# A change to a kernel

A Trainium2 kernel in raw Bass. Each change is traced through the code before it is run; then its result is given, and at the end why.

## The inputs

From the reference program:

~~~python
D_MODEL = 1024
BATCH = 1
SEQ = 256
DEPTH = 1
NSA_HEADS = 8
NSA_KV_GROUPS = 2
NSA_HEADS_PER_GROUP = NSA_HEADS // NSA_KV_GROUPS
NSA_HEAD_DIM = 64
CMP_BLOCK = 32
CMP_STRIDE = 16
CMP_RATIO = CMP_BLOCK // CMP_STRIDE
CMP_HIDDEN = 256
SLC_BLOCK = 64
SLC_TOPK = 16
WINDOW = 512
Q_BLOCK = 128
GLA_HEADS = 4
GLA_KEY_DIM = 64
GLA_VAL_DIM = 128
GLA_RANK = 16
GLA_TAU = 16.0
GLA_CHUNK = 64
MOE_GROUPS = 4
MOE_EXPERTS_PER_GROUP = 8
MOE_N_EXPERTS = MOE_GROUPS * MOE_EXPERTS_PER_GROUP
MOE_TOPK = 2
MOE_D_FF = 512
ROPE_THETA = 10000.0
EPS = 1e-6
NEG_INF = -1e30
FORCED_SCORE = 1e4
NSA_Q_W = NSA_HEADS * NSA_HEAD_DIM
NSA_KV_W = NSA_KV_GROUPS * NSA_HEAD_DIM
GLA_QK_W = GLA_HEADS * GLA_KEY_DIM
GLA_V_W = GLA_HEADS * GLA_VAL_DIM
IN_SPLITS = (NSA_Q_W,) + (NSA_KV_W,) * 6 + (3 * NSA_HEADS, GLA_QK_W, GLA_QK_W, GLA_V_W, GLA_RANK, GLA_V_W, D_MODEL, D_MODEL)
IN_WIDTH = sum(IN_SPLITS)
DEPTH_2 = 2
GRID_W = 64
CTX_LEN = 256
NORM_EPS = 1e-6
HEAD_DIM = 64
A_HEADS = 8
def setup_inputs(seed=0):
    out = dict(first_inputs(seed))
    for name, value in second_inputs(seed + 1).items():
        if name != "x":
            out[name + "_2"] = value
    return out
def setup_inputs(seed=0):
    import zlib
    import numpy as np
    out = dict(_drawn_inputs(seed))
    spreads = {}
    factors = {'cmp_pos_k': 8.0,
     'cmp_b1_k': 8.0,
     'cmp_b2_k': 8.0,
     'cmp_pos_v': 3.959,
     'cmp_b1_v': 8.0,
     'cmp_b2_v': 5.321,
     'gla_norm_g': 3.635,
     'b_grp': 3.368,
     'b_exp': 6.514,
     'g_final': 2.736,
     'ada_b_2': 7.038,
     'norm_g_2': 8.0,
     'a_sink_2': 8.0,
     'b_q_norm_g_2': 8.0,
     'b_w_uq_2': 4.258,
     'b_kv_norm_g_2': 8.0,
     'c_rpb_2': 8.0}
    for name, (base, spread) in spreads.items():
        noise = np.random.default_rng([zlib.crc32(name.encode()), seed]).standard_normal(out[name].shape)
        drawn = base * np.exp(spread * noise) if base else spread * noise
        out[name] = __import__('jax').numpy.asarray(drawn.astype(out[name].dtype))
    for name, factor in factors.items():
        out[name] = (out[name] * factor).astype(out[name].dtype)
    return out
~~~

## The kernel

This version passes the check below. Parts that the changes do not touch are left out, as marked.

~~~python
from collections import namedtuple
from contextlib import ExitStack
import numpy as np
import concourse.bass as bass
from concourse import mybir
from concourse.alu_op_type import AluOpType as ALU
F32 = mybir.dt.float32
F32R = mybir.dt.float32r
I32 = mybir.dt.int32
U32 = mybir.dt.uint32
ACT = mybir.ActivationFunctionType
X = mybir.AxisListType.X
# ... lines 13 to 15 left out
GROUP = 4
# ... lines 17 to 27 left out
Tile = namedtuple("Tile", "v src full n slot")
# ... lines 29 to 41 left out
        self.ps, self.full, self.evac = ps, full, evac
# ... lines 43 to 92 left out
def rows_at(v, n):
    if isinstance(v, tuple):
# ... lines 95 to 107 left out
class Weights:
    def __init__(self, views, sems, source, over):
        self.views, self.sems, self.source, self.over = views, sems, source, over
        self.ring, self.side = None, ""
        self.fours, self.context = None, None
        self.n = [0] * len(views)
        self.tiles, self.order, self.last, self.ahead_of, self.fresh = {}, [], {}, {}, {}
        self.done, self.ends = {}, {}
    def take(self, name):
        ring = self.fours if name[0] in "GUD" else self.context if self.context and name.startswith("ctx/") else self.ring
        key, src, i = (self.side, name), self.source[name.split("/")[-1]], ring.next()
        if isinstance(self.views[i], tuple):
            self.n[i] += 16 * len(self.views[i])
            v, s, at = [], [], 0
            for y in self.views[i]:
                x = y.shape[1] // src.shape[2]
                v.append(shaped(y, (src.shape[0], x, src.shape[2])))
                s.append(src[:, at:at + x, :])
                at += x
            self.tiles[key] = Tile(tuple(v), tuple(s), self.sems[i], self.n[i], i)
        else:
            self.n[i] += 16
            self.tiles[key] = Tile(shaped(self.views[i], src.shape), src, self.sems[i], self.n[i], i)
# ... lines 131 to 153 left out
def build(nc, d, out):
    with ExitStack() as ctx:
        sems = {}
        def sem(name):
            if name not in sems:
                sems[name] = ctx.enter_context(nc.semaphore(name))
            return sems[name]
        def sb(name, shape, dt=F32):
            return ctx.enter_context(nc.sbuf_tensor(name, shape, dt))
        ps = [ctx.enter_context(nc.psum_tensor(f"ps{i}", [128, 512], F32)) for i in range(8)]
# ... lines 164 to 184 left out
        class Region:
            def __init__(self, lo, hi):
                self.at, self.hi = lo, hi
            def __call__(self, name, shape, dt=F32):
# ... lines 189 to 191 left out
                with ExitStack() as s:
                    if self.at:
                        s.enter_context(nc.sbuf_tensor(f"under_{name}", [128, self.at], F32))
# ... lines 195 to 306 left out
        grows = grow[:, :, :].rearrange("p i (m n) -> p i m n", m=2)
        xsm = xs[:, :, :].rearrange("p i (m n) -> p i m n", m=2)
        Q, E, go = la, tmp, q
        rsrow, gateT = cum[:, 0, :], tmp[0:56, 0, :]
        hsum = bT[:, 0, :]
        vcd, cmpT = yn[0:120, 0, :], yn[0:120, 1, 0:256].rearrange("p (i t) -> p i t", i=2)
        ynT, ogT = qT, kT
        grown = bP[:, 0:2, :].rearrange("p a n -> p (a n)")
        kd = [bS[:, i, 0:256].rearrange("p (g a r) -> p g a r", g=2, a=2) for i in range(2)]
        rows = cq[:, :, :].rearrange("p i n -> p (i n)")[:, 0:768].rearrange("p (i h r) -> p i h r", i=2, h=4)
        nsink = rs
        ZT1 = xs[:, :, :].rearrange("p i n -> p (i n)").rearrange("p (k t) -> p k t", k=8)
        A_, V_, G_ = (Steps(None, sem(f"{n}_step")) for n in ("act", "dve", "pool"))
        source = {"sm": d["w_sm"]}
        def quarters(name, src):
            for c in range(4):
                source[f"{name}.{c}"] = src[:, 2 * c:2 * c + 2, :]
        def square(name, w, rows="(p k) n -> p k n"):
            w = w.rearrange(rows, k=8)
            for c in range(2):
                quarters(f"{name}{c}", w[:, :, 512 * c:512 * c + 512])
        for n in ("gqk", "gv", "q", "kv", "gr", "cq", "kva", "qa", "za", "zb"):
            quarters(n, d["w_" + n])
        for x in range(2):
            for c in range(2):
                quarters(f"m{x}{c}", d["w_m"][2 * x + c])
        square("out", d["w_out"])
        square("bo", d["ab_out_w"], "(k p) n -> p k n")
        square("co", d["c_out_w"], "(k p) n -> p k n")
        for j in range(8):
            quarters(f"c{j}", d["w_c"][j])
        for c in range(4):
            if c < 2:
                source[f"kvc.{c}"] = d["w_kvc"][:, 4 * c:4 * c + 4, :]
            source[f"w1k.{c}"] = d["w1k"][:, 4 * c:4 * c + 4, :]
            source[f"w1v.{c}"] = d["w1v"][:, 4 * c:4 * c + 4, :]
            for x in range(2):
                source[f"bias{c}.{x}"] = d["bias"][c // 2][:, 4 * (c % 2) + 2 * x:4 * (c % 2) + 2 * x + 2, :]
        for l in range(2):
            for c in range(6):
                quarters(f"ada{l}{c}", d["w_ada"][l, c])
        for n, rows_ in (("nsa", "(k p) n -> p k n"), ("gla", "(p k) n -> p k n")):
            for c in range(2):
                for x in range(2):
                    source[f"p{n}{c}.{x}"] = d["w_proj_" + n].rearrange(rows_, k=4)[:, 2 * x:2 * x + 2, c * 512:c * 512 + 512]
        for k in range(3):
            source[f"uq.{k}"] = d["b_w_uq"].rearrange("(p k) n -> p k n", k=3)[:, k:k + 1, :]
        for k in range(2):
            source[f"ukv.{k}"] = d["b_w_ukv"].rearrange("(p k) n -> p k n", k=2)[:, k:k + 1, :]
        for x in range(32):
            y, a = x // GROUP, x % GROUP
# ... lines 358 to 364 stand in the diff
        lev0, amask0 = const_o["lev"][0], const_o["amask"][0]
        ring += [rt[:, :, :].rearrange("p a b -> p (a b)"), cst[:, lev0:lev0 + SLOT], cst[:, amask0:amask0 + SLOT]]
        EXTRA, EXTRA_FOUR = (28, 29, 30, 31), 32
        CONTEXT, FOURS, ONCE_FOURS = (12, 19, 20, 21), (EXTRA_FOUR, 13, 14, 15), (16, 17, 18, 33, 35)
        EARLY_FOURS = (17, 18)
        TWO_HALVES, GROW, PIECES = 33, 34, 35
        w_full = [sem(f"w{i}") for i in range(len(ring))]
        OTHER = {22 + x: 13 + x for x in range(6)}
        over = {13: (0, 1, 2, 3), 14: (4, 5, 6, 7), 15: (8, 9, 10, 11)}
        over.update({22 + x: (2 + x,) for x in range(6)})
        extra = [Region(EXTRA_AT + x * SLOT, EXTRA_AT + 4 * SLOT)(f"w_{EXTRA[x]}", [128, SLOT]) for x in range(4)]
        extra.append(Region(EXTRA_AT, EXTRA_AT + 4 * SLOT)(f"w_{EXTRA_FOUR}", [128, 4 * SLOT]))
        over[EXTRA_FOUR] = EXTRA
        extra.append((grow[:, :, :].rearrange("p i n -> p (i n)"), bSPT[:, 3:7, :].rearrange("p i n -> p (i n)")))
        extra.append(growc)
        extra.append((vT[:, 4:8, :].rearrange("p k t -> p (k t)"), junk, *(places_[:, i, 16:32, :].rearrange("p e j -> p (e j)") for i in range(2)),
                      ckc[:, :, :].rearrange("p i n -> p (i n)"), cqc[:, :, :].rearrange("p i n -> p (i n)")[:, 0:512]))
        W = Weights([x if isinstance(x, tuple) else x[:, :] for x in ring + ring[2:8] + extra], w_full + w_full[13:19] + [sem(f"w{x}") for x in (*EXTRA, EXTRA_FOUR, TWO_HALVES, GROW, PIECES)], source, over)
        W.ring = Ring(*EXTRA[1:], *range(10), EXTRA[0])
        class Split:
            def __init__(self, tag, ab):
                self.names, self.on_pool, self.ab = [], [], ab
                self.whole = sem(f"{tag}_whole")
                self.parts = [sem(f"{tag}_parts{i}") for i in range(NAB)]
                self.used = sem(f"{tag}_used")
                self.n_used = 0
                self.done = {}
                self.at = {}
            def add(self, name, on_pool=False):
                if name not in self.names:
                    self.names.append(name)
                    self.on_pool.append(on_pool)
                    W[name]
                return self.names.index(name)
            def a(self, j):
                return shaped(self.ab[:, j % NAB, 0, :], W[self.names[j]].v.shape)
            def b(self, j):
                return shaped(self.ab[:, j % NAB, 1, :], W[self.names[j]].v.shape)
            def ready(self, e, j):
                e.wait_ge(self.parts[j % NAB], j // NAB + 1)
            def gone(self, j, ins):
                ins.then_inc(self.used, 1)
                self.n_used += 1
                self.done[j] = (self.used, self.n_used)
        S1, S2 = Split("s1", ab0), Split("s2", ab1)
        def act_splits(e, sp, name, more=0):
            upto = min(sp.names.index(name) + 1 + more, len(sp.names))
            for j in range(sp.at.get("act", 0), upto):
                w = W[sp.names[j]]
                if j >= NAB:
                    e.wait_ge(*sp.done[j - NAB])
# ... lines 416 to 477 left out
        def mm(e, out_, pairs, start=True, stop=True):
            for i, (l, r) in enumerate(pairs):
                ins = e.matmul(out_, l, r, start=start and i == 0, stop=stop and i == len(pairs) - 1)
            return ins
# ... lines 482 to 562 left out
        def pe_attend(e, at, ring_, need):
# ... lines 564 to 566 left out
            for step in range(at.n + 4):
# ... lines 568 to 588 left out
                if 0 <= i < at.n:
# ... lines 590 to 593 left out
                    mm(e, t.ps[:, 0:64], [(at.T[:, i % 3, j * 128:(j + 1) * 128], v) for j, v in enumerate(u["v"])]).then_inc(t.full, 1)
        def dve_attend(e, at, steps, bias_ready=None):
            for step in range(at.n + 4):
                yield
                i = step - 1 + at.soon
                if 0 <= i < at.n:
# ... lines 600 to 607 left out
                    elif u["mode"] == "biased":
# ... lines 609 to 621 left out
                    elif u["mode"] == "biased":
# ... lines 623 to 635 left out
        def act_attend(e, at):
            for step in range(at.n + 4):
                yield
                i = step - 1 + at.soon
                if 0 <= i < at.n:
# ... lines 641 to 649 left out
                    else:
                        src = at.S[:, i % 2, 0:nk] if u["mode"] == "masked" else t.ps[:, 0:nk]
                        ins = e.activation(p[:, 0:nk], src, ACT.Exp, bias=m[:, 1:2], scale=sc, accum_out=m[:, 2:3])
                        if u["mode"] == "plain":
                            ins.then_inc(t.evac, 1)
                        elif not at.sink:
# ... lines 656 to 799 left out
        def act_pairs(e, at, more=None):
            for step in range(at.n + 1):
                if step < at.n:
                    m = st[:, step % 4, :]
                    for hp in range(2):
# ... lines 805 to 810 left out
                        src = bS[:, hp, :] if at.masked else t.ps[:, :]
                        ins = e.activation(bP[:, u % 3, :], src, ACT.Exp, bias=m[:, hp:hp + 1], scale=-1.0, accum_out=m[:, 2 + hp:3 + hp])
# ... lines 813 to 961 left out
        def pe_decayed(e, ring):
# ... lines 963 to 995 left out
            for i in range(2):
                t = bank.take(ring, "gla_o")
                free(e, t)
                for hh in range(4):
# ... lines 1000 to 1003 left out
                    ins = mm(e, t.ps[:, v], pairs)
# ... lines 1005 to 1235 left out
        def pe_first(e):
# ... lines 1237 to 1332 left out
            for m in range(2):
# ... lines 1334 to 1338 left out
                for g in range(2):
                    ins = mm(e, t.ps[0:15, g * 64:g * 64 + 64], [(hid[:, m, c, 15 * g:15 * g + 15], w2[:, c, :]) for c in range(2)])
# ... lines 1341 to 1553 left out
        def dve_first(e):
# ... lines 1555 to 1598 left out
            for m, t in enumerate(bank["kvc"]):
# ... lines 1600 to 1606 left out
                for g in range(2):
                    for jp in range(2):
                        p0 = 64 * jp
                        src = bS[p0:p0 + 64, g ^ jp, 0:256].rearrange("p (n s) -> p s n", s=16)
                        for half in range(2):
                            ins = e.tensor_tensor(Bt[p0:p0 + 64, m, 8 * half:8 * half + 8, 15 * g:15 * g + 15], src[:, jp:16:2, half:half + 15],
# ... lines 1613 to 2207 left out
        GROUPS = 32 // GROUP
# ... lines 2209 to 2216 left out
        def pe_route(e, steps):
# ... lines 2218 to 2220 left out
            for i in range(2):
# ... lines 2222 to 2225 left out
                mm(e, t.ps[:, 0:128], [(vT[:, k, i * 128:(i + 1) * 128], wr[k]) for k in range(8)]).then_inc(t.full, 1)
# ... lines 2227 to 2230 left out
            mm(e, t.ps[:, 0:32], [(C("before"), A[:, 0, :])])
            mm(e, t.ps[:, 32:64], [(C("ones"), A[:, 0, :]), (C("before"), A[:, 1, :])])
            mm(e, t.ps[:, 64:96], [(C("ones"), A[:, 0, :]), (C("ones"), A[:, 1, :])]).then_inc(t.full, 1)
# ... lines 2234 to 2269 left out
                chain(e.tensor_tensor(oh, x, top.to_broadcast([128, 2, n]), ALU.is_equal))
                chain(e.tensor_tensor(oh, oh, bc(C("desc")[:, 8 - n:8], 1, 2), ALU.mult))
                chain(e.tensor_reduce(dn[:, :, 0], oh, X, ALU.max))
                chain(e.tensor_tensor(oh, oh, dn.to_broadcast([128, 2, n]), ALU.is_equal))
            chain(e.tensor_reduce(m1[:, :, 0], g4, X, ALU.max))
            e.tensor_tensor(eg, g4, m1.to_broadcast([128, 2, 4]), ALU.subtract).then_inc(lowered, 1)
            first_max(oh4, g4, m1, 4)
            groups = tb_.rearrange("p i (g e) -> p i g e", g=4)
            for i in range(2):
                V_.did(e.tensor_tensor(groups[:, i], e32[:, i], bc(oh4[:, i], 2, 8), ALU.mult))
            V_.after()
            for i in range(2):
                V_.did(e.tensor_reduce(in8[:, i], groups[:, i].rearrange("p g e -> p e g"), X, ALU.add))
            V_.after()
            chain(e.tensor_reduce(ma[:, :, 0], in8, X, ALU.max))
            first_max(oh8, in8, ma, 8)
            chain(e.scalar_tensor_tensor(out=t8, in0=oh8, scalar=NEG, in1=in8, op0=ALU.mult, op1=ALU.add))
            chain(e.tensor_reduce(mb[:, :, 0], t8, X, ALU.max))
            first_max(oh8b, t8, mb, 8)
            e.tensor_tensor(e2, mb, ma, ALU.subtract).then_inc(lowered, 1)
            chain(e.tensor_tensor(t8, oh8, oh8b, ALU.add))
            av = A.rearrange("p i (g e) -> p i g e", g=4)
            e.tensor_tensor(av[:, 0], bc(t8[:, 0], 1, 4), bc(oh4[:, 0], 2, 8), ALU.mult)
            e.tensor_tensor(av[:, 1], bc(t8[:, 1], 1, 4), bc(oh4[:, 1], 2, 8), ALU.mult).then_inc(routing, 1)
            e.wait_ge(route_exp, GROUP_TOP)
            V_.did(e.tensor_reduce(sg[:, :, 0], eg, X, ALU.add))
            e.wait_ge(route_exp, SECOND_TOP)
            chain(e.tensor_scalar(dn, e2, 1.0, None, ALU.add))
            chain(e.tensor_tensor(dn, dn, sg, ALU.mult))
            chain(e.reciprocal(c1, dn))
            chain(e.tensor_tensor(c2, c1, e2, ALU.mult))
            chain(e.tensor_tensor(oh8, oh8, c1.to_broadcast([128, 2, 8]), ALU.mult))
            chain(e.tensor_tensor(oh8b, oh8b, c2.to_broadcast([128, 2, 8]), ALU.mult))
            chain(e.tensor_tensor(oh8, oh8, oh8b, ALU.add))
            cv = comb[:, :, :].rearrange("p i (g e) -> p i g e", g=4)
            e.tensor_tensor(cv[:, 0], bc(oh8[:, 0], 1, 4), bc(oh4[:, 0], 2, 8), ALU.mult)
            e.tensor_tensor(cv[:, 1], bc(oh8[:, 1], 1, 4), bc(oh4[:, 1], 2, 8), ALU.mult).then_inc(routing, 1)
            t = bank["count"][0]
            e.wait_ge(t.full, t.n)
            e.wait_ge(routing, ONEHOT)
            V_.did(e.tensor_reduce(cnt[:, :], t.ps[:, 64:96], X, ALU.max))
            e.scalar_tensor_tensor(out=key[:, :, :], in0=t.ps[:, 0:64].rearrange("p (i e) -> p i e", i=2), scalar=1.0, in1=A,
                                   op0=ALU.add, op1=ALU.mult).then_inc(t.evac, 1)
            V_.after()
            e.tensor_copy(flag[:, :], cnt[0:1, :]).then_inc(routing, 1)
            e.wait_ge(t.evac, t.n)
            dve_places(e, 0)
            some(steps, 4)
        def dve_places(e, x):
            for i in range(2):
                ins = e.tensor_tensor(places_[:, i, x:x + 8, :], bc(C("iota")[:, 0:CAP], 1, 8), bc(key[:, i, x:x + 8], 2, CAP), ALU.is_equal)
# ... lines 2321 to 2326 stand in the diff
            if at <= CTX_LAST:
                return CTX_NORM2 * (at - CTX_FROM) / (CTX_LAST - CTX_FROM)
            return CTX_NORM2 + (CTX_WORK - CTX_NORM2) * (at - CTX_LAST) / (CTX_POINTS - CTX_LAST)
        def pe_sparse(e, steps):
            pace = Pace(steps)
            def gather(p, parts=(0, 4)):
                for k0 in parts:
                    t = sbank.take(MOE, "gather")
                    free(e, t)
                    e.wait_ge(placed, p * GROUP // 8 + 1)
                    e.wait_ge(scaled_h, 2)
                    for k in range(4):
                        ins = mm(e, t.ps[:, k * 128:(k + 1) * 128],
                                 [(xs[:, i, (k0 + k) * 128:(k0 + k + 1) * 128],
                                   places_[:, i, GROUP * p:GROUP * p + GROUP, :].rearrange("p e j -> p (e j)")) for i in range(2)])
                    ins.then_inc(t.full, 1)
            def up(p, n):
                t = sbank.take(MOE, n)
                free(e, t)
                for c in range(4):
                    name = f"{n.upper()}{p}.{c}"
                    if n == "g" and c % 2 == 0:
                        x = sbank["gather"][2 * p + c // 2]
                        e.wait_ge(x.evac, x.n)
                    w = W[name]
                    e.wait_ge(w.full, w.n)
                    for k in range(2):
                        for a in range(GROUP):
                            o = slice(CAP * a, CAP * a + CAP)
                            ins = e.matmul(t.ps[o, :], ve[:, p % 2, 2 * c + k, o], rows_at(w.v, 2 * a + k), start=c + k == 0, stop=c + k == 4)
                    if c < 3:
                        ins.then_inc(up_used, 1)
                        W.release(name, up_used, 6 * p + 3 * (n == "u") + c + 1)
                    else:
                        ins.then_inc(t.full, 1)
                        W.release(name, t.full, t.n)
                    pace.go()
            def put_back(p):
                for x in sbank["weights"][p:p + 1] + sbank["y"][2 * p:2 * p + 2]:
                    e.wait_ge(x.evac, x.n)
                if p == GROUPS - 1:
                    for b in range(4):
                        e.wait_ge(bank.evac[b], bank.n[b])
                    for x in sbank["put"][-4:]:
                        e.wait_ge(x.evac, x.n)
                for i in range(2):
                    for c in range(2):
                        if p < GROUPS - 1:
                            t = sbank.take(MOE, "put")
                            free(e, t)
                            to, done = t.ps, t.full
                        else:
                            to, done = ps[2 * i + c], summed
                        e.matmul(to[:, :], sw[:, p % 2, i * 128:(i + 1) * 128], yk[:, p % 2, c * 512:c * 512 + 512],
                                 start=True, stop=True).then_inc(done, 1)
            def weights(p):
                t = sbank.take(MOE, "weights")
                free(e, t)
                e.wait_ge(weighed, p + 1)
                for i in range(2):
                    ins = e.transpose(t.ps[:, i * 128:(i + 1) * 128], gwt[:, p % 2, i].rearrange("p e j -> p (e j)"), ident)
                ins.then_inc(t.full, 1)
            def down(p):
                x = sbank["turn"][p]
                e.wait_ge(x.evac, x.n)
# ... lines 2392 to 2407 stand in the diff
                        ins.then_inc(down_used, 1)
                        W.release(f"D{p}.{f}", down_used, 3 * p + f + 1)
                    else:
                        W.release(f"D{p}.{f}", t.full, t.n)
                    if p + f == 0:
                        pe_last_quarter(e, "cq", 416)
                    pace.go()
            def pe_idle_last(e, n):
                b = MOE.banks[MOE.at % len(MOE.banks)]
                t = Use(ps[b], sbank.full[b], sbank.evac[b], sbank.n[b] + 1)
                free(e, t)
                pe_idle(e, t, n, LEV)
            def turn(p):
                t, x = sbank.take(MOE, "turn"), sbank["u"][p]
                free(e, t)
                e.wait_ge(x.evac, x.n)
                for f in range(4):
                    ins = e.transpose(t.ps[:, f * 128:(f + 1) * 128], hp_[p % 2][:, f * 128:(f + 1) * 128], ident)
                ins.then_inc(t.full, 1)
            gather(0)
            for p in range(GROUPS):
                up(p, "g")
                if p > 0:
                    put_back(p - 1)
                up(p, "u")
                weights(p)
                if p < GROUPS - 1:
                    gather(p + 1, (0,))
                turn(p)
                if p < GROUPS - 1:
                    gather(p + 1, (4,))
                down(p)
            pace.rest()
            put_back(GROUPS - 1)
        def act_sparse(e, steps):
            pace = Pace(steps)
            for p in range(GROUPS):
                for _ in range(4):
                    pace.follow()
                t = sbank["g"][p]
                e.wait_ge(t.full, t.n)
                if p > 0:
                    x = sbank["u"][p - 1]
                    e.wait_ge(x.evac, x.n)
                e.activation(sl, t.ps[:, :], ACT.Silu).then_inc(t.evac, 1)
                for _ in range(4):
                    pace.follow()
                t = sbank["turn"][p]
                e.wait_ge(t.full, t.n)
                if p >= 2:
                    x = sbank["y"][2 * (p - 2) + 1]
# ... lines 2459 to 2472 left out
        def dve_sparse(e, steps):
# ... lines 2474 to 2495 left out
            for p in range(GROUPS):
# ... lines 2497 to 2518 left out
                if p < GROUPS - 1:
                    gathered(p + 1)
                for _ in range(4):
                    pace.follow()
            pace.rest()
        def pool_sparse(e, steps):
            pace = Pace(steps)
            e.wait_ge(routing, COMBINED)
            for p in range(GROUPS):
                e.wait_ge(placed, p * GROUP // 8 + 1)
                if p >= 2:
                    x = sbank["weights"][p - 2]
                    e.wait_ge(x.full, x.n)
                e.tensor_tensor(gwt[:, p % 2], places_[:, :, GROUP * p:GROUP * p + GROUP, :],
                                bc(comb[:, :, GROUP * p:GROUP * p + GROUP], 3, CAP), ALU.mult).then_inc(weighed, 1)
                for _ in range(12):
                    pace.follow()
            pace.rest()
        dbank = Banks(ps, [None] * 4 + [sem(f"moe_full{i}") for i in range(4)], [None] * 4 + [sem(f"moe_evac{i}") for i in range(4)])
        DENSE = Ring(4, 5, 6, 7)
        d_silu, d_h, d_down = sem("many_silu"), sem("many_h"), sem("many_down")
        combT = bP[0:32, 0, 0:256]
        cb = bP[:, 1, :].rearrange("p (a t) -> p a t", a=2)
        dsl = bP[:, 2, :].rearrange("p (a t) -> p a t", a=2)
        dhT = places_[:, :, :, :].rearrange("p i e j -> p (i e j)").rearrange("p (a f t) -> p a f t", a=2, f=4)
        def pe_dense(e, steps):
            def up(x):
                t = dbank.take(DENSE, "cb")
                free(e, t)
                if x == 0:
                    g = dbank["combT"][0]
                    e.wait_ge(g.evac, g.n)
                e.matmul(t.ps[:, 0:256], ident[0:32, x:x + 1].to_broadcast([32, 128]), combT, start=True, stop=True).then_inc(t.full, 1)
                for c in range(4):
                    for n in "gu":
                        W[f"{n}{x}.{c}"]
                for f in range(4):
                    t = dbank.take(DENSE, "f")
                    free(e, t)
                    for n, o in (("g", 0), ("u", 256)):
                        for k in range(8):
                            w = W[f"{n}{x}.{k // 2}"]
                            if f == 0 and k % 2 == 0:
                                e.wait_ge(w.full, w.n)
                            ins = e.matmul(t.ps[:, o:o + 256], w.v[:, k % 2, f * 128:(f + 1) * 128], vT[:, k, :], start=k == 0, stop=k == 7)
                    ins.then_inc(t.full, 1)
                for c in range(4):
                    for n in "gu":
                        W.release(f"{n}{x}.{c}", t.full, t.n)
            def down(x):
                e.wait_ge(d_h, 4 * x + 4)
                for f in range(4):
                    w = W[f"d{x}.{f}"]
# ... lines 2572 to 2578 stand in the diff
                if x < 31:
                    ins.then_inc(d_down, 1)
                for f in range(4):
                    W.release(f"d{x}.{f}", *((d_down, x + 1) if x < 31 else (summed, 4)))
            for k in ahead:
                if W.tiles[k].slot in (*ONCE_FOURS, GROW):
                    e.wait_ge(W.tiles[k].full, W.tiles[k].n)
            pe_last_quarter(e, "cq", 416)
            e.wait_ge(scaled_h, 2)
            for i in range(2):
                for k0 in (0, 4):
                    t = dbank.take(DENSE, "rows")
                    free(e, t)
                    for k in range(4):
                        ins = e.transpose(t.ps[:, k * 128:(k + 1) * 128], turned_rows(i)[:, k0 + k, :], ident)
                    ins.then_inc(t.full, 1)
            for t in dbank["rows"]:
                e.wait_ge(t.evac, t.n)
            Pace(steps).rest()
            for b in range(4):
                e.wait_ge(bank.evac[b], bank.n[b])
            t = dbank.take(DENSE, "combT")
            e.wait_ge(routing, COMBINED)
            for i in range(2):
                ins = e.transpose(t.ps[0:32, i * 128:(i + 1) * 128], comb[:, i, :], ident)
            ins.then_inc(t.full, 1)
            for x in range(32):
                up(x)
                down(x)
        def act_dense(e, steps):
            act_evac(e, "ctx/cq", [cqc[:, i, :] for i in range(2)])
            Pace(steps).rest()
            t = dbank["combT"][0]
            e.wait_ge(t.full, t.n)
            e.activation(combT, t.ps[0:32, 0:256], ACT.Copy).then_inc(t.evac, 1)
            for x in range(32):
                t = dbank["cb"][x]
                e.wait_ge(t.full, t.n)
                if x >= 2:
                    e.wait_ge(d_h, 4 * x - 4)
                e.activation(cb[:, x % 2, :], t.ps[:, 0:256], ACT.Copy).then_inc(t.evac, 1)
                for f in range(4):
                    n, t = 4 * x + f, dbank["f"][4 * x + f]
                    e.wait_ge(t.full, t.n)
                    if n >= 2:
                        e.wait_ge(d_h, n - 1)
                    e.activation(dsl[:, f % 2, :], t.ps[:, 0:256], ACT.Silu).then_inc(d_silu, 1)
        def dve_dense(e, steps):
            for n, t in enumerate(dbank["rows"]):
                i, k0 = n // 2, n % 2 * 4
                e.wait_ge(t.full, t.n)
# ... lines 2630 to 2632 left out
            for x in range(32):
# ... lines 2634 to 2637 left out
                for f in range(4):
                    t, o = dbank["f"][4 * x + f], dhT[:, x % 2, f, :]
# ... lines 2640 to 2800 left out
        last_half, last_sq = sem("last_half"), sem("last_sq")
        def act_last_squares(e, c):
            for i in range(2):
                o = slice(c * 512, c * 512 + 512)
                if c == 0:
                    e.wait_ge(last_half, i + 1)
# ... lines 2807 to 2890 left out
        def dve_residual(e, name, c, n0):
            for i in range(2):
                t, o = bank[name][i], h[:, i, c * 512:c * 512 + 512]
                V_.after()
                if n0 == 2 and 0 < 2 * c + i < 3:
                    e.wait_ge(last_half, 2 * c + i)
# ... lines 2897 to 2904 left out
                elif n0 == 2:
                    ins.then_inc(last_half, 1)
# ... lines 2907 to 2915 left out
        def dve_second(e):
# ... lines 2917 to 3045 left out
            for c in range(2):
                dve_lin(e, S2, f"co{c}")
                dve_residual(e, f"co{c}", c, 2)
                if c == 0:
                    all_emptied(e, "grown1")
                    e.wait_ge(last_half, 2)
# ... lines 3052 to 3077 left out
            def lower_bo1(step):
                if step == 3:
                    rest_splits(e, "pool", S2, "bo0.1")
            pool_pairs(e, LAT, lower_bo1)
            e.wait_ge(*use("lat_s"))
            for c in range(2):
                out_lower(e, ZT, c, c + 1, o_lower)
            rest_splits(e, "pool", S2, "bo1.3")
            pool_rsqrt(e, 0, 2, (res_sq, 2))
            for i in range(2):
                pool_norm(e, i, UA, UB)
            e.wait_ge(lower, 12)
            e.memset(Bm[:, :, 256:512], 0.0).then_inc(bias_zero, 1)
            e.wait_ge(bias_zero, 1)
            def bias(p):
                j, i = p // 2, p % 2
                name = f"bias{j // 2}.{j % 2}"
                w = W[name]
                e.wait_ge(w.full, w.n)
                if p >= 2:
                    e.wait_ge(*NEAR.top(2 * p - 3))
                e.tensor_tensor(Bm[:, 2 * i:2 * i + 2, 0:256].rearrange("p h (r k) -> p h r k", k=64), bc(bc(C("colmask"), 1, 4), 1, 2),
                                w.v[:, :, 256 * i:256 * i + 256].rearrange("p h (r k) -> p h r k", k=64), ALU.subtract).then_inc(bias_set, 1)
                W.release(name, bias_set, 2 * j + 2)
            def ahead_one(step):
                if step == 0:
                    bias(0)
                if step < 15:
                    bias(step + 1)
                if step in (8, 12):
                    out_lower(e, ZT1, (step - 8) // 4, 5 + (step - 8) // 4, o_lower)
            pool_pairs(e, NEAR, ahead_one)
            out_lower(e, ZT1, 2, 7, o_lower)
            for i in range(2):
                e.wait_ge(last_sq, 3 + i)
                G_.did(e.tensor_scalar(ss[:, i:i + 1], ss[:, i:i + 1], ss[:, 2 + i:3 + i], EPS, ALU.add, ALU.add))
                G_.after()
                e.tensor_tensor(rs[:, i:i + 1], ss[:, i:i + 1], nhalf[:, 0:1], ALU.pow).then_inc(rooted, 1)
        def fetch(e, k):
            side, name = k
            w = W.tiles[k]
            for q in W.ahead_of[k]:
                e.wait_ge(*(W.done.get((side, q[1])) or W.done["", q[1]]))
            if w.slot in EARLY_FOURS:
                e.wait_ge(*use("ogT"))
            elif w.slot in (*CONTEXT, GROW) and W.fresh[k]:
                e.wait_ge(*W.done["", "pgla1.1"])
            elif w.slot == TWO_HALVES:
                e.wait_ge(*use("mxT"))
            elif w.slot == PIECES:
                e.wait_ge(*use("router"))
# ... lines 3129 to 3135 stand in the diff
                e.dma_start(w.v, w.src).then_inc(w.full, 16)
        def sp_first(e):
            e.dma_start(cst[:, 0:first_n], d["const"][:, 0:first_n]).then_inc(load_x, 16)
            e.dma_start(h[:, 0:2, :], d["x"].rearrange("o (t p) d -> p (o t) d", p=128)).then_inc(load_x, 16)
            e.dma_start(sml[:, 0:first_s], d["small"][:, 0:first_s]).then_inc(load0, 16)
            e.dma_start(post[:, :], d["pos"]).then_inc(load0, 16)
            for k in W.order[0:9]:
                fetch(e, k)
            e.dma_start(cst[:, first_n:amask0], d["const"][:, first_n:amask0]).then_inc(load1, 16)
            e.dma_start(sml[:, first_s:], d["small"][:, first_s:]).then_inc(load1, 16)
            e.dma_start(h[:, 2:4, :], d["ctx"].rearrange("o (t p) d -> p (o t) d", p=128)).then_inc(load1, 16)
            soon = [k for k in ahead if W.tiles[k].slot in EARLY_FOURS]
            for k in W.order[9:n_first]:
                if k[1] == "pgla1.0":
                    for q in soon:
                        fetch(e, q)
                fetch(e, k)
            by_slot = {W.tiles[k].slot: k for k in ahead}
            for x in (*FOURS[0:2], TWO_HALVES, FOURS[2], 16, PIECES, FOURS[3], GROW):
                fetch(e, by_slot[x])
        def sp_experts(e, side):
            for k in W.order:
                if k[0] == side and k not in ahead:
                    fetch(e, k)
            for k in second[0:8]:
                p = W.ends[side][W.tiles[k].slot]
                w = W.tiles[k]
                e.wait_ge(*(W.done.get((side, p[1])) or W.done["", p[1]]))
                e.dma_start(w.v, w.src).then_inc(w.full, 16)
            p = W.ends[side][CONTEXT[3]]
            e.wait_ge(*(W.done.get((side, p[1])) or W.done["", p[1]]))
            e.dma_start(cst[:, amask0:], d["const"][:, amask0:]).then_inc(load1, 16)
        def sp_second(e):
            for k in second[8:]:
                fetch(e, k)
            for i in range(2):
                e.wait_ge(out_ready, i + 1)
                e.dma_start(out.rearrange("o (t p) d -> p (o t) d", p=128)[:, i, :], xs[:, i, :]).then_inc(s_out, 16)
            e.wait_ge(s_out, 32)
        def counts():
            return (list(bank.n), {n: list(v) for n, v in bank.named.items()}, halves.n, A_.n, V_.n, G_.n, [r.at for r in (ALL, FOUR, MOE)])
        def back_to(c):
            bank.n, bank.named, halves.n, A_.n, V_.n, G_.n = list(c[0]), {n: list(v) for n, v in c[1].items()}, *c[2:6]
            for r, at in zip((ALL, FOUR, MOE), c[6]):
                r.at = at
        def experts(e, few, many, planned=False):
            e.wait_ge(routing, FLAGGED)
            v = e.value_load(flag[:, :])
            c = counts()
            with e.If(v < CAP + 1):
                W.enter("few")
# ... lines 3187 to 3218 left out
        def _(e):
# ... lines 3220 to 3223 left out
            W.fours = Fours(FOURS, (*FOURS[0:3], PIECES, 17, 18, 16, TWO_HALVES, FOURS[3]))
# ... lines 3225 to 3258 left out
def constants():
# ... lines 3260 to 3299 left out
    return np.concatenate([np.asarray(o[n], f).reshape(128, w) for n, w in CONST], 1)
def tiles(w, k, *cols):
    w = w.reshape(128, k, w.shape[1])
    return np.ascontiguousarray(np.concatenate([w[:, :, c] for c in cols], 2))
def kernel(**inputs):
# ... lines 3305 to 3314 left out
    def kmaj(v, k):
        return v.reshape(128, k)
    def tmaj(v, k):
        return v.reshape(k, 128).T
    def rep(v):
        return np.broadcast_to(v.reshape(1, -1), (128, v.size))
    def pairs(pos):
        return pos.reshape(16, 128).T
    def half(s, n):
        return slice(s.start + n * 64, s.start + n * 64 + 64)
    wr = np.concatenate([a["w_grp"][0], a["w_exp"][0]], 1).reshape(128, 288)
    wa2 = np.zeros((128, 256), f)
    wa2[0:16] = a["gla_w_a2"][0]
    small = {
        "gmix": kmaj(a["g_mix"][0], 8), "gffn": kmaj(a["g_ffn"][0], 8), "gfin": kmaj(a["g_final"], 8),
        "ng0": kmaj(a["norm_g_2"][0], 8), "ng1": kmaj(a["norm_g_2"][1], 8), "fin2": kmaj(a["final_g_2"], 8),
        "qng": kmaj(a["b_q_norm_g_2"][0], 3), "kvng": kmaj(a["b_kv_norm_g_2"][0], 2),
        "glang": kmaj(a["gla_norm_g"][0], 4), "b1k": tmaj(a["cmp_b1_k"][0], 2), "b1v": tmaj(a["cmp_b1_v"][0], 2),
        "glaba": tmaj(a["gla_b_a"][0], 2),
        "cc": np.stack([kmaj(a["c_2"][0], 8), kmaj(a["c_ctx_2"], 8)], 2).reshape(128, 16),
        "adab": a["ada_b_2"].reshape(2, 3, 128, 8).transpose(2, 0, 1, 3).reshape(128, 48),
        "posk": pairs(a["cmp_pos_k"][0]), "posv": pairs(a["cmp_pos_v"][0]),
        "w2k": a["cmp_w2_k"][0].reshape(2, 128, 64).transpose(1, 0, 2).reshape(128, 128),
        "w2v": a["cmp_w2_v"][0].reshape(2, 128, 64).transpose(1, 0, 2).reshape(128, 128),
        "wr": wr, "wa2": wa2, "b2k": rep(a["cmp_b2_k"][0]), "b2v": rep(a["cmp_b2_v"][0]),
        "brout": np.concatenate([rep(a["b_grp"][0]), rep(a["b_exp"][0])], 1), "sink": rep(a["a_sink_2"][0]),
    }
    pos = a["positions"][0]
    ends = np.zeros(128, np.int64)
    ends[0:15] = 16 * np.arange(15) + 31
    t = np.arange(256)
    dr = t[None, :] // 64 - t[:, None] // 64 + 7
    dc = np.clip(t[None, :] % 64 - t[:, None] % 64 + 15, 0, 30)
    bias = a["c_rpb_2"][0][:, dr, dc].reshape(2, 8, 2, 128, 256).transpose(0, 3, 1, 2, 4).reshape(2, 128, 8, 512)
    def pos_tile(w):
        return np.ascontiguousarray(w.reshape(16, 128, 256).transpose(1, 0, 2))
    def by_fours(w):
        return w.reshape(8, 4, 128, 4, 2, 512).transpose(0, 3, 2, 1, 4, 5).reshape(8, 4, 128, 8, 512)
    ada = a["ada_w_2"].reshape(2, 128, 8, 3, 128, 8).transpose(0, 3, 5, 1, 2, 4)
    ada = ada.reshape(2, 6, 4, 128, 8, 128).transpose(0, 1, 3, 4, 2, 5).reshape(2, 6, 128, 8, 512)
    send = {
        "const": constants(),
        "small": np.concatenate([np.asarray(small[n]).reshape(128, w) for n, w in SMALL], 1),
        "pos": np.stack([pos[0:128], pos[128:256], pos[ends]], 1),
        "x": a["x"], "ctx": a["ctx_2"],
        "w_gqk": tiles(w_in, 8, col[8], col[9]), "w_sm": tiles(np.concatenate([w_in, np.zeros((1024, 16), f)], 1), 8, col[11], slice(c[15], c[15] + 16), col[7]),
        "w_gv": tiles(w_in, 8, col[10]), "w_q": tiles(w_in, 8, col[0]),
        "w_kv": tiles(w_in, 8, col[3], col[5], col[4], col[6]),
        "w_kvc": tiles(w_in, 8, *[half(col[m], g) for m in (1, 2) for g in range(2)]),
        "w1k": pos_tile(a["cmp_w1_k"][0]), "w1v": pos_tile(a["cmp_w1_v"][0]),
        "w_gr": tiles(w_in, 8, col[12]),
# ... lines 3366 to 3372 stand in the diff
        "w_za": tiles(ab, 8, slice(768, 1280)), "w_zb": tiles(ab, 8, slice(1952, 2464)),
        "w_cq": tiles(ab, 8, slice(1280, 1664), slice(1920, 1952)),
        "b_w_uq": a["b_w_uq_2"][0], "b_w_ukv": a["b_w_ukv_2"][0], "ab_out_w": a["ab_out_w_2"][0],
        "w_c": np.stack([tiles(cin, 8, slice(512 * j, 512 * j + 512)) for j in range(8)]),
        "bias": np.ascontiguousarray(bias), "c_out_w": a["c_out_w_2"][0],
    }
    nc = _bacc.Bacc("TRN2", target_bir_lowering=False, num_devices=1, dynamic_dma_scratch_size=64)
    arrays, d = {}, {}
    for name, v in send.items():
        v = np.ascontiguousarray(v)
        arrays[f"in_{name}"] = v
        d[name] = nc.dram_tensor(f"in_{name}", v.shape, _mybir.dt.from_np(v.dtype), kind="ExternalInput").ap()
    out = nc.dram_tensor("out_0", (1, 256, 1024), _mybir.dt.float32, kind="ExternalOutput").ap()
    build(nc, d, out)
    r = _run(nc, [arrays], core_ids=[0])
    return r.results[0]["out_0"]
~~~

## The check

Each version is built for the chip and then run in the instruction-level simulator with its race detector on. The run must end, and the outputs must be finite and agree with the reference within bounds. A version can fail by a data race, a semaphore race, a deadlock, NaN or inf, wrong values, a read of memory that it has not written, or a refusal by the build. The simulator fills memory that was never written with NaN and refuses most reads of bytes that still belong to an earlier tile. The race detector takes semaphore waits and drains, with what follows from them, as order. Queue order serves between TensorE's matmuls and transposes, except in the row-tile case below; on another engine it does not order a compute instruction's write after an earlier compute instruction's read, whatever the distance. It also counts as data races, when nothing orders them, two engines on one PSUM bank and 32-partition quadrant, reads included; two matmuls from different row tiles of one tiling mode into one bank and quadrant; and two Pool instructions in which different Q7 cores both read or both write the same 16 partitions, the cores being counted from each operand's start partition. A wait on an engine's compute instruction covers its earlier compute instructions. Most reads of SBUF or PSUM bytes last written under another tensor's name are refused, padding included.

## Change 1, to the kernel above

~~~diff
--- before.py
+++ after.py
@@ -358,7 +358,7 @@
             for c in range(4):
                 source[f"g{x}.{c}"] = d["w_gate"][y, c][:, 2 * a:2 * a + 2, :]
                 source[f"u{x}.{c}"] = d["w_up"][y, c][:, 2 * a:2 * a + 2, :]
-                source[f"d{x}.{c}"] = d["w_down"][y, c][:, a:a + 1, :]
+                source[f"d{x}.{c}"] = d["w_down"][y, c].rearrange("p (h b) (t n) -> p h (b t) n", h=2, t=2)[:, :, a, :]
         for y in range(32 // GROUP):
             for c in range(4):
                 source[f"G{y}.{c}"], source[f"U{y}.{c}"], source[f"D{y}.{c}"] = (d["w_" + n][y, c] for n in ("gate", "up", "down"))
@@ -2321,6 +2321,8 @@
             ins.then_inc(placed, 1)
         sbank = Banks(ps, [None] * 4 + [sem(f"moe_full{i}") for i in range(4)], [None] * 4 + [sem(f"moe_evac{i}") for i in range(4)])
         up_used, down_used = sem("up_used"), sem("down_used")
+        LAST_DOWN = f"D{GROUPS - 1}.3"
+        behind_half, BEHIND_HALF = W.sems[TWO_HALVES], 16 * len(W.views[TWO_HALVES]) + 16
         weighed = sem("weighed")
         CTX_WORK, CTX_POINTS, CTX_FROM, CTX_LAST, CTX_NORM2 = 1901, 94, 8, 81, 1552
         def ctx_target(at):
@@ -2392,16 +2394,19 @@
                 use_ = [sbank.take(MOE, "y") for _ in range(2)]
                 for f in range(4):
                     w = W[f"D{p}.{f}"]
-                    if p == GROUPS - 1 and f > 0:
-                        pe_idle_last(e, 5)
+                    if p == GROUPS - 1 and f == 2:
+                        pe_idle_last(e, 4)
                     e.wait_ge(w.full, w.n)
                     for c, t in enumerate(use_):
                         if f == 0:
                             free(e, t)
+                        if f"D{p}.{f}" == LAST_DOWN and c == 1:
+                            pe_idle_last(e, 2)
+                            e.wait_ge(behind_half, BEHIND_HALF)
                         for a in range(GROUP):
                             o = slice(CAP * a, CAP * a + CAP)
                             ins = e.matmul(t.ps[o, :], hT[:, p % 2, f * 128 + CAP * a:f * 128 + CAP * a + CAP],
-                                           w.v[:, a, c * 512:c * 512 + 512], start=f == 0, stop=f == 3)
+                                           w.v[:, 2 * c + a // 2, a % 2 * 512:a % 2 * 512 + 512], start=f == 0, stop=f == 3)
                         if f == 3:
                             ins.then_inc(t.full, 1)
                     if f < 3:
@@ -2572,7 +2577,7 @@
                     e.wait_ge(w.full, w.n)
                 for i in range(2):
                     for c in range(2):
-                        ins = mm(e, ps[2 * i + c][:, :], [(dhT[:, x % 2, f, i * 128:(i + 1) * 128], W[f"d{x}.{f}"].v[:, 0, c * 512:c * 512 + 512])
+                        ins = mm(e, ps[2 * i + c][:, :], [(dhT[:, x % 2, f, i * 128:(i + 1) * 128], W[f"d{x}.{f}"].v[:, c, :])
                                                           for f in range(4)], start=x == 0, stop=x == 31)
                         if x == 31:
                             ins.then_inc(summed, 1)
@@ -3129,7 +3134,10 @@
                 e.wait_ge(scaled_h, 2)
             elif [x for x in W.fresh[k] if x >= 10 and x not in EXTRA]:
                 e.wait_ge(*use("out1"))
-            if isinstance(w.v, tuple):
+            if name == LAST_DOWN:
+                e.dma_start(w.v[:, 0:2, :], w.src[:, 0:2, :]).then_inc(w.full, 16)
+                e.dma_start(w.v[:, 2:4, :], w.src[:, 2:4, :]).then_inc(behind_half, 16)
+            elif isinstance(w.v, tuple):
                 for v, src in zip(w.v, w.src):
                     e.dma_start(v, src).then_inc(w.full, 16)
             else:
@@ -3366,7 +3374,7 @@
         "w_m": np.stack([tiles(w_in, 8, slice(c[13] + 512 * j, c[13] + 512 * j + 512)) for j in range(4)]),
         "w_proj_nsa": a["w_proj_nsa"][0], "w_proj_gla": a["w_proj_gla"][0], "w_out": a["w_out"][0],
         "w_gate": by_fours(a["w_gate"][0]), "w_up": by_fours(a["w_up"][0]),
-        "w_down": a["w_down"][0].reshape(8, 4, 4, 128, 1024).transpose(0, 2, 3, 1, 4),
+        "w_down": a["w_down"][0].reshape(8, 4, 4, 128, 2, 512).transpose(0, 2, 3, 4, 1, 5).reshape(8, 4, 128, 4, 1024),
         "w_ada": np.ascontiguousarray(ada),
         "w_qa": tiles(ab, 8, slice(0, 512)),
         "w_kva": tiles(ab, 8, slice(512, 768), slice(1664, 1920)),
~~~

### Trace

1. The hunks, in order.
   - Hunk 1: `source["d{x}.{c}"]` becomes a rearranged slice of `d["w_down"][y, c]`, shape [128,2,512] where it was [128,1,1024].
   - Hunk 2: adds `LAST_DOWN = "D7.3"` (GROUPS = 32 // 4 = 8), `behind_half = W.sems[33]` and `BEHIND_HALF = 16*len(W.views[33]) + 16`.
   - Hunk 3: `down(p)` moves the idle matmuls, adds a wait on `behind_half` before c = 1 of D7.3, and indexes `w.v` by `2*c + a//2` and `a%2*512`.
   - Hunk 4: `pe_dense` reads `.v[:, c, :]`.
   - Hunk 5: `fetch` loads D7.3 with two DMAs, one on `w.full` and one on `behind_half`.
   - Hunk 6: the host array `w_down` gets a new layout with the old outer shape.

2. Layout on the host. The old array was [y, f, p, a, n], n < 1024. The new one reshapes to (y, a, f, p, c, n), n < 512, and transposes by (0,2,3,4,1,5) to (y, f, p, c, a, n). Its last three dims 2 x 4 x 512 = 4096 are reshaped to 4 x 1024. Block (c, a) is number 4c + a among blocks of 512, so its row is (4c+a)//2 = 2c + a//2 and its column is (a%2)*512.
   Hunk 3 reads `w.v[:, 2 * c + a // 2, a % 2 * 512:a % 2 * 512 + 512]`. First trip c=0, a=0: row 0, column 0. Middle c=0, a=3: row 1, column 512. Last c=1, a=3: row 3, column 512. All three name block 4c + a, so the sparse operand is the intended one.

3. The dense source. Does the rearrange select the same block? In `"p (h b) (t n) -> p h (b t) n"` with h=2, t=2, row is 2h + b and column is 512t + n. Block 4c + a has c = h and a = 2b + t. The merged (b t) has strides 1024 and 512 with t counting 2, so it is one stride of 512 and the merge exists. `[:, :, a, :]` gives [128, 2, 512], whose index h is the half c. Expert x = 5: y = 1, a = 1, so b = 0, t = 1: row 2h, column 512, as step 2 gives.
   `take` for a lowercase name uses the ordinary or context ring and `shaped(self.views[i], src.shape)`; the tile still has 1024 elements. `pe_dense` then reads `.v[:, c, :]`, [128,512], one PSUM bank of output. The index agrees.

4. The new semaphore's index. `W.sems` is `w_full + w_full[13:19] + [...]`. The overlay keys `22 + x` for six x, followed by EXTRA 28..31, put `len(ring)` at 22; 22 + 6 = 28, so 28..31 are EXTRA, 32 is EXTRA_FOUR, 33 is TWO_HALVES. `W.views` follows the same order, and view 33 is the tuple `(grow..., bSPT...)`, length 2. So BEHIND_HALF = 32 + 16 = 48.

5. Does the count on w33 really stand at 32 before D7.3? The slot is in `ONCE_FOURS`, and the Fours order `(*FOURS[0:3], PIECES, 17, 18, 16, TWO_HALVES, FOURS[3])` lists it once. `sp_first` fetches it through `by_slot`, and the tuple branch issues two DMAs of 16. The body of Fours is left out; the printed names say one use. The total is 32, then 48 after the second half of D7.3.

6. Could the wait for 48, or the earlier wait for 32, be met by the wrong increments? The eighth entry is slot 33; counting G0.0-3 and U0.0-3 makes it U0.3. PE waits for its `w.n` = 32 in `up(0, "u")`. The D7.3 fetch first runs `for q in W.ahead_of[k]: e.wait_ge(*W.done...)`. With four slots in rotation, tile 95's predecessor is tile 91, U7.3, released by a `t.full` from PE long after the wait for 32.
   The DMA page of the Trainium skill warns that two in-flight DMAs on one semaphore can fill each other's count. Here the first two have fully landed, with a waiting PE as witness, before the third is issued. The value 48 therefore means exactly the second half's sixteen engines. No mixture is possible.

7. Does each PE read have its bytes? `fetch` writes `w.v[:, 0:2, :]` with `w.full` and `w.v[:, 2:4, :]` with `behind_half`. For f = 3, c = 0 reads rows 0 and 1 after `e.wait_ge(w.full, w.n)`; that slot still gains just 16, the amount `take` counts for a non-tuple view. c = 1 reads rows 2 and 3 only after `e.wait_ge(behind_half, BEHIND_HALF)`. Both DMAs come after the same slot waits, so neither overwrites a tile still being read. The tuple slots are once-only and spent early, so D7.3 is a plain [128,4,1024] view and the slice is legal.

8. Reuse of the slot. Release is `W.release(f"D{p}.{f}", t.full, t.n)` with t the second y bank. Its increment hangs on the last c = 1 matmul, which follows both waits on PE, and matmuls complete in program order. A later DMA gated on that release is thus after both loads and all reads. Could `second[0:8]` start too soon? They wait on `W.done` of `W.ends`, which for the slots under D7.3 is the same release.

9. Deadlock. SP issues the second DMA right behind the first with no wait between. PE's wait on 48 depends only on that. Lowercase `d7.3` on the many side does not equal `LAST_DOWN`, so the dense branch neither raises nor awaits this extra 16. Each side is consistent.

10. The idle matmuls. `pe_idle_last` takes the next MOE bank without advancing. In p = 7 the takes are g (i), put i+1..i+4, u i+5, weights i+6, turn i+7, y i+8 and i+9, so the next is i+10. `sbank` gives semaphores to four banks, 4..7, and i+10 falls on the bank of weights(7). The two y banks are i+8 and i+9: different banks, so an idle group opened between c = 0 and c = 1 clears no accumulation bit of y.
    `free(e, t)` waits for that bank's evacuation, already met at f = 2. Could another engine be in that bank at the later point? weights(7) has been evacuated, and `put_back(7)` writes `ps[2*i+c]`, banks 0..3. After c = 0 the first y bank may be evacuated while PE idles, but that is another bank.

11. What the idle reads. `pe_idle`'s body and LEV are left out. The old program already idled after D7.2's release, before waiting for D7.3. The moved idle still stands before D7.3's release, and the intervening c = 0 matmuls raise only the first y bank's `full`, on which no printed weight fetch waits. Dropping the idle at f = 1 removes a `free` wait on the weights bank; that is repeated at f = 2 and in `put_back`'s own `x.evac` wait.

12. Accumulation in down. `start=f == 0, stop=f == 3` is unchanged, and each a writes its own 32-partition quadrant of the y bank with 512 columns. Operand lengths and partitions are as before.

13. Weighing. No fault was found. The riskiest new access is the c = 1 read of rows 2 and 3 of D7.3, closed by `e.wait_ge(behind_half, BEHIND_HALF)` with a count that only the second DMA can complete. What remains uncertain is the unseen Fours body and LEV. The forecast is that the version passes.

Verdict before the run: it passes the check (chance of passing: 88 in 100).

### Result

The version passed the check.

## Why change 1 passed

A near version deadlocked:

~~~text
DeadlockException: Deadlock detected!
simulate(): machine quiescent with 37 timeline(s) still parked — deadlock:
  core 0 I-11045: parked on SemWait { wait: SyncWait { sync_type: semaphore, id: 229, ant_name: Some("moe_full3"), wait_mode: sem_ge_imm, wait_value: Some(23), wait_reg: None }, receive_overhead_ns: 4 }
  core 0 I-14646: parked on SemWait { wait: SyncWait { sync_type: semaphore, id: 223, ant_name: Some("summed"), wait_mode: sem_ge_imm, wait_value: Some(1), wait_reg: None }, receive_overhead_ns: 7 }
[cut]
~~~

From that version to this one:

~~~diff
--- before.py
+++ after.py
@@ -2323,5 +2323,5 @@
         up_used, down_used = sem("up_used"), sem("down_used")
         LAST_DOWN = f"D{GROUPS - 1}.3"
-        last_half, LAST_HALF = W.sems[TWO_HALVES], 16 * len(W.views[TWO_HALVES])
+        behind_half, BEHIND_HALF = W.sems[TWO_HALVES], 16 * len(W.views[TWO_HALVES]) + 16
         weighed = sem("weighed")
         CTX_WORK, CTX_POINTS, CTX_FROM, CTX_LAST, CTX_NORM2 = 1901, 94, 8, 81, 1552
@@ -2403,5 +2403,5 @@
                         if f"D{p}.{f}" == LAST_DOWN and c == 1:
                             pe_idle_last(e, 2)
-                            e.wait_ge(last_half, LAST_HALF)
+                            e.wait_ge(behind_half, BEHIND_HALF)
                         for a in range(GROUP):
                             o = slice(CAP * a, CAP * a + CAP)
@@ -3137,5 +3137,5 @@
             if name == LAST_DOWN:
                 e.dma_start(w.v[:, 0:2, :], w.src[:, 0:2, :]).then_inc(w.full, 16)
-                e.dma_start(w.v[:, 2:4, :], w.src[:, 2:4, :]).then_inc(last_half, 16)
+                e.dma_start(w.v[:, 2:4, :], w.src[:, 2:4, :]).then_inc(behind_half, 16)
             elif isinstance(w.v, tuple):
                 for v, src in zip(w.v, w.src):
~~~

The easiest place to break is the semaphore behind D7.3's second half. `down` and `fetch` are nested functions of `build`, so they read its variables when they are called, not where the variable is first bound. This version uses `behind_half`, bound once in the printed lines, to `W.sems[TWO_HALVES]`. Two tuple DMAs bring that semaphore to 32 and the new DMA to 48, which is `BEHIND_HALF`.

The near version used `last_half`. Further down, `build` rebinds it: `last_half, last_sq = sem("last_half"), sem("last_sq")`. Both nested functions then used that other semaphore, while `LAST_HALF` stayed 32. The DMA adds 16, and the residual steps that also increment it come later, so PE waits for ever.

The message fits. `sbank.take` runs 8 × 8 + 7 × 4 = 92 times, 23 per bank over four banks. The wait for `moe_full3` at 23 is thus for the last take, the second y bank, and `summed` comes from the `put_back` behind it. PE's own park is cut off, so this pair is likely.

The added 16 matters separately. On the slot's own semaphore, 32 is already reached early, so a wait for 32 would not cover the new DMA (not run). The rule is Python scoping, from the code.

On a chip. No chip run of this version is shown, and a pass in the simulator leaves that open.

The trace in hindsight. Steps 4 to 7 decided it: slot 33, 32 from the tuple, 48 after the new DMA, rows 2 and 3 read behind that wait. All recount correctly.

No step asked whether `behind_half` is rebound later in `build`, the fault of the near version. Step 4 checked only the first binding.

Step 9 is false in "PE's wait on 48 depends only on that": 48 also needs the 32 from the earlier fetch, which step 6 shows PE has already waited for.

Step 5 (one use of slot 33), step 6 (U0.3, "With four slots in rotation") and step 11 (the idle's reads) rest on left-out lines. The pass supports the count of 32 and the idle's reads, in the simulator.

To carry over. When a change adds a variable to a large build function whose nested functions read it, search the whole function for a later assignment to that name, as well as recounting the semaphore's total.
